# A change to a kernel

A Trainium2 kernel in raw Bass. Each change is traced through the code before it is run; then its result is given, and at the end why.

## The inputs

From the reference program:

~~~python
D_MODEL = 1024
BATCH = 1
SEQ = 256
DEPTH = 1
N_MEM = 256
EPS = 1e-6
MIX_WIDTH = D_MODEL
M_HEADS = 4
M_WIDTH = MIX_WIDTH // 2
M_DV = M_WIDTH // M_HEADS
M_DK = M_DV // 2
CONV_K = 4
CHUNK = 64
F_BIAS_LO = 3.0
F_BIAS_HI = 6.0
A_HEADS = 4
A_DV = 128
A_WIDTH = A_HEADS * A_DV
Q_LORA = 256
KV_LORA = 128
NOPE_DIM = 128
ROPE_DIM = 64
A_QK = NOPE_DIM + ROPE_DIM
ROPE_THETA = 10000.0
Q_BLOCK = 128
IN_SPLITS = (M_WIDTH, M_WIDTH, M_WIDTH, M_HEADS, M_HEADS, Q_LORA, KV_LORA, ROPE_DIM)
IN_COLS = sum(IN_SPLITS)
X_HEADS = 4
X_HD = 128
X_WIDTH = X_HEADS * X_HD
D_FF = 4 * D_MODEL
N_META = 16
ATT_HEADS = 8
ATT_KV_HEADS = 2
ATT_HEAD_DIM = 64
WINDOW = 128
WINDOW_CHUNKS = WINDOW // CHUNK
GLA_HEADS = 4
GLA_DK = 64
GLA_DV = 128
GLA_GATE_RANK = 16
GLA_GATE_TEMP = 16.0
D_FF_2 = 2816
ATT_Q = ATT_HEADS * ATT_HEAD_DIM
ATT_KV = ATT_KV_HEADS * ATT_HEAD_DIM
GLA_QK = GLA_HEADS * GLA_DK
GLA_V = GLA_HEADS * GLA_DV
_drawn_inputs = setup_inputs
def setup_inputs(seed=0):
    out = dict(first_inputs(seed))
    for name, value in second_inputs(seed + 1).items():
        if name != "x":
            out[name + "_2"] = value
    return out
def setup_inputs(seed=0):
    import zlib
    import numpy as np
    out = dict(_drawn_inputs(seed))
    spreads = {}
    factors = {'conv_b': 5.226,
     'b_igate': 64.0,
     'm_out_g': 7.969,
     'cq_norm_g': 5.137,
     'ckv_norm_g': 3.007,
     'qk_norm_q': 4.508,
     'qk_norm_k': 5.397,
     'a_out_g': 4.573,
     'norm_x_g': 8.0,
     'norm_mem_g': 8.0,
     'xq_norm_g': 8.0,
     'xk_norm_g': 8.0,
     'norm_ffn_g': 3.607,
     'ffn1_norm_2': 8.0,
     'mix_norm_2': 7.394,
     'gla_gate_b_2': 6.749,
     'gla_out_norm_2': 29.878,
     'att_sinks_2': 8.0,
     'ffn2_norm_2': 33.053}
    for name, (base, spread) in spreads.items():
        noise = np.random.default_rng([zlib.crc32(name.encode()), seed]).standard_normal(out[name].shape)
        drawn = base * np.exp(spread * noise) if base else spread * noise
        out[name] = __import__('jax').numpy.asarray(drawn.astype(out[name].dtype))
    for name, factor in factors.items():
        out[name] = (out[name] * factor).astype(out[name].dtype)
    return out
~~~

## The kernel

This version passes the check below. Parts that the changes do not touch are left out, as marked.

~~~python
from contextlib import ExitStack
import numpy as np
import concourse.bass as bass
from concourse import mybir
from concourse.alu_op_type import AluOpType as ALU
F32 = mybir.dt.float32
F32R = mybir.dt.float32r
I32 = mybir.dt.int32
ACT = mybir.ActivationFunctionType
AX = mybir.AxisListType.X
P = 128
D = 1024
EPS = 1e-6
T1 = 256
T2 = 272
NMETA = 16
# ... lines 17 to 20 left out
NRAW = 6
NHL = 4
SL = 4 * T2
# ... lines 24 to 44 left out
VEC = {}
# ... lines 46 to 52 left out
def constants():
# ... lines 54 to 67 left out
    for t in range(2):
# ... lines 69 to 76 left out
        d[:, o:o + len(keys)] = np.where(seen, dist, np.float32(1e33))
    put("dist", d)
    same = (r[:, None] // 64 == r[None, :] // 64) & (r[:, None] <= r[None, :])
    put("gmask", np.concatenate([same, same], 1).astype(np.float32))
    s = np.ones((1, T2), np.float32)
    s[0, 0] = 0
    s[0, 16::64] = 0
    put("scan", np.repeat(s, P, 0))
    inv = (np.float32(1.0) / (np.float32(10000.0) ** (np.arange(0, 64, 2, dtype=np.float32) / np.float32(64))))
    put("invf", np.concatenate([inv, inv, inv, inv]).astype(np.float32)[:, None])
    put("shift", np.repeat(np.float32([0, 0.25]), 64)[:, None])
    put("turn", np.repeat(np.float32([0, 0.25 * TWO_PI]), 64)[:, None])
    put("sign", np.concatenate([-np.ones(32), np.ones(32)]).astype(np.float32)[:, None])
    put("eps", np.full((P, 1), EPS, np.float32))
    put("one", np.ones((P, 1), np.float32))
    sel = np.zeros((4, 512), np.float32)
    for h in range(4):
        sel[h, 128 * h:128 * h + 128] = 1
    put("sel", sel)
# ... lines 96 to 112 stand in the diff
        self.count, self.value, self.known, self.sems = {}, {}, None, {}
    def up(self, name, *keys, by=1):
        n = self.count.get(name, 0) + by
        self.count[name] = n
        for key in keys:
            self.value[name, key] = n
        return self.sems.get(name), by
    def at(self, name, key):
        return self.sems.get(name), 1 if self.known is None else self.known[name, key]
# ... lines 122 to 127 left out
class Gemm:
    def __init__(self, K, groups, order=None, lead=0, plain=0):
        self.K, self.groups, self.lead, self.plain = K, groups, lead, plain
        self.numbers = list(range(K // P))
        self.by_place = order or self.numbers
    def width(self, g):
        return sum(c for _, _, _, c in self.groups[g][0])
    def units(self, g):
        per = min(self.K // P, SLOT // self.width(g))
        order = self.numbers if g < self.plain else self.by_place
        first = [[k] for k in order[:self.lead]]
        return first + [order[i:i + per] for i in range(self.lead, len(order), per)]
def columns(w, n, width=512, r0=0):
    per = width // P
    return [([(w, r0, width * g, width)], [(128 * j, 128, per * g + j) for j in range(per)])
            for g in range(n // width)]
# ... lines 144 to 148 left out
    return [([(w, 0, c, 512)], [(128 * j, 128, (n, j0 + j)) for j in range(4)]) for n, j0, c in named]
def same_place(n):
    pairs = [(8 * i + j, 8 * i + j + 4) for i in range((n + 7) // 8) for j in range(4) if 8 * i + j + 4 < n]
# ... lines 152 to 159 stand in the diff
    "memv": Gemm(D, [([("wkv_x", 0, 512, 512)], [(128 * j, 128, ("mv", j)) for j in range(4)])]),
    "uq": Gemm(256, [([("w_uq", 0, 384 * g, 384)],
                      [(192 * h, 128, ("qn", 2 * g + h)) for h in range(2)]
                      + [(192 * h + 128, 64, ("qr", 2 * g + h)) for h in range(2)]) for g in range(2)]),
    "ukv": Gemm(128, [([("w_ukv", 0, 0, 1024)], [(256 * h, 128, ("kn", h)) for h in range(4)])]),
    "w_out": Gemm(D, columns("w_out", D), OUT_ORDER),
    "wq_x": Gemm(D, columns("wq_x", 512)),
    "wo_x": Gemm(512, columns("wo_x", D)),
    "ff1a": Gemm(D, [([("w_ff1", 0, 512 * g, 512)], [(128 * j, 128, 4 * g + j) for j in range(4)])
                     for g in range(4)]),
    "ff1b": Gemm(D, [([("w_ff1", 0, 2048 + 512 * g, 512)], [(128 * j, 128, 4 * g + j) for j in range(4)])
                     for g in range(4)]),
    "ff2a": Gemm(2048, columns("w_ff2", D)),
    "ff2b": Gemm(2048, columns("w_ff2", D, r0=2048)),
    "sw1": Gemm(D, swiglu_columns("ffn1_w_gate_2", "ffn1_w_up_2"), same_place(8), plain=1),
    "dn1": Gemm(FF2, columns("ffn1_w_down_2", D), same_place(22)),
    "in2": Gemm(D, [([("w_in_2", 0, 2304, 16), ("w_in_2", 0, 768, 256)],
# ... lines 177 to 180 left out
    "gvr": Gemm(D, wide("w_in_2", (("gv", 0, 1280), ("gr", 0, 1792))), same_place(8), plain=1),
    "gab": Gemm(D, wide("w_in_2", (("ga", 0, 2320), ("ga", 4, 2832), ("gb", 0, 3344), ("gb", 4, 3856))), same_place(8)),
    "branch": Gemm(512, [([(n, 0, 512 * g, 512)], [(128 * j, 128, (kind, 4 * g + j)) for j in range(4)])
                         for g in range(2) for n, kind in (("w_branch_att_2", "a"), ("w_branch_gla_2", "b"))]),
    "out2": Gemm(D, columns("w_out_2", D)),
    "sw2": Gemm(D, swiglu_columns("ffn2_w_gate_2", "ffn2_w_up_2")),
# ... lines 187 to 192 stand in the diff
    "sw1": lambda tag: tag[1] if tag[0] == "u" else None, "sw2": lambda tag: tag[1] if tag[0] == "u" else None,
    "branch": lambda tag: tag[1] if tag[0] == "b" else None,
}
def first_columns(name, g, i):
    ks, width = GEMM[name].units(g)[i], GEMM[name].width(g)
    skew = {"sw1": 0, "dn1": 0, "in2": g == 2, "gvr": g, "gab": 1}.get(name)
    at, shift = [], 0
    for n, k in enumerate(ks):
        while skew is not None and (n * width // 16 + shift - k - skew) % 4:
            shift += 1
        at.append(n * width + 16 * shift)
# ... lines 204 to 206 left out
def split_blocks(parts, half, name, g, i):
    at, width = first_columns(name, g, i), GEMM[name].width(g)
    step = at[1] - at[0] if len(at) > 1 else width
    assert all(a == at[0] + n * step for n, a in enumerate(at)) and at[0] + len(at) * step <= PITCH
    return parts[:, half, at[0]:at[0] + len(at) * step].rearrange("p (k c) -> p k c", c=step)[:, :, 0:width]
def streamed_after(name, k):
    if name in ("small", "uv", "o"):
        return [("first_split", k)]
# ... lines 215 to 227 left out
class Plan:
    def __init__(self):
        self.steps, self.loads, self.did = [], [], set()
        self.unit, self.half, self.half_before, self.unit_last = {}, {}, {}, {}
# ... lines 232 to 258 left out
        self.unit[name, g, i] = v
# ... lines 260 to 263 left out
    def gemm(self, name, parts=None):
        gm, late = GEMM[name], None
        for g, (_, tiles) in enumerate(gm.groups):
            if parts is not None and g not in parts:
                continue
            units = gm.units(g)
            for i in range(len(units)):
                for k in units[i]:
# ... lines 272 to 276 left out
                for j, (_, _, tag) in enumerate(tiles):
                    if i == 0:
                        yield from self.until(banks=1)
                        self.take("gemm", name, tag)
                    self.step("tile", name, g, i, j)
# ... lines 282 to 288 stand in the diff
                        if name == "o":
                            yield from self.until(("mem_split", 7))
                        if name == "memk":
                            yield from self.until(("rope", "k"), ("latent_split", 2))
                        if name == "w_out":
                            yield from self.until(("evac", "o", 0, 3), ("rstd_sum", "mem"))
# ... lines 295 to 298 left out
                        self.step("evac", name, g, j)
# ... lines 300 to 309 left out
        for _ in range(n):
# ... lines 311 to 335 left out
    def rstd(self, tag, *after):
# ... lines 337 to 343 left out
    def norm(self, tag, after, scaled=True):
        n = 1 if tag == "kr" else 2
        if tag in ("kr", "qr"):
            yield from self.until(("zeroed", "squares"))
        for i in range(n):
            yield from self.until(*after(i))
            self.step("norm_square", tag, i)
            yield True
        for i in range(n):
            yield from self.until(banks=1)
            self.take("norm", tag, i)
            self.step("norm_sum", tag, i)
            yield True
        for i in range(n):
            self.step("norm_rs", tag, i)
            self.leave("norm", tag, i)
            yield True
            if scaled:
                self.step("scaled", tag, i)
                yield True
# ... lines 364 to 395 left out
    def first_block(self):
        self.weave({
# ... lines 398 to 405 left out
            "W": self.gemm("w_out"), "x": self.rstd("x", ("evac", "w_out", 1, 3)), "Q": self.gemm("wq_x"),
            "k": self.norm("kx", lambda i: [("evac", "memk", 0, 2 * i + 1), ("y_split", "mla", 3),
                                           ("y_split", "mlstm", 3)]),
            "l": self.norm("qx", lambda i: [("evac", "wq_x", 0, 2 * i + 1), ("y_split", "mla", 3)]),
# ... lines 410 to 420 left out
    def swiglu(self, i):
        sw = self.gemm(f"sw{i}")
        self.run(sw, 12)
        self.run(self.rstd(f"f{i}"))
        self.run(sw)
        self.run(self.gemm(f"dn{i}"))
# ... lines 427 to 432 stand in the diff
    def zeros(self):
        for name in ("gates", "squares", "key", "queries", "mlstm"):
            self.step("zeroed", name)
            yield True
    def first_squares(self):
        for k in range(8):
            yield from self.until(("first_split", k))
            self.step("first_square", k)
            yield True
        yield from self.rstd("mix")
# ... lines 443 to 448 left out
    def mem_splits(self):
# ... lines 450 to 454 left out
        yield from self.rstd("mem")
    def mem_values(self):
        for i in range(2):
            yield from self.single("mem_turned", i, after=[("evac", "memv", 0, 3), ("y_split", "mlstm", 3)],
                                   banks=1)
    def mla_latent(self):
        yield from self.until(("evac", "small", 0, 1), ("evac", "small", 0, 2), ("evac", "small", 0, 3))
        self.step("latent_square")
        yield True
        yield from self.until(banks=1)
# ... lines 465 to 469 left out
        yield True
        for i in range(3):
# ... lines 472 to 478 stand in the diff
    def mla_products(self):
        yield from self.gemm("uq")
# ... lines 481 to 483 left out
        for j in range(4):
# ... lines 485 to 487 left out
            self.step("evac", "ukv", 0, j)
# ... lines 489 to 509 left out
        before = [("scores", tag, h - 1)] * (h >= 1) + [("turn", tag, h - 2)] * (h >= 2)
# ... lines 511 to 564 left out
        yield from self.until(banks=1)
# ... lines 566 to 588 left out
        before = [("mlstm_scores", h - 1)] * (h >= 1) + [("mlstm_values", h - 2)] * (h >= 2)
# ... lines 590 to 602 left out
        yield from self.until(banks=2)
# ... lines 604 to 631 left out
        for _ in range(4):
# ... lines 633 to 673 left out
        before = [("window_scores", h - 1)] * (h >= 1) + [("window_turn", h - 2)] * (h >= 2)
# ... lines 675 to 706 left out
        for kind in ("ga", "gb"):
# ... lines 708 to 713 left out
def views(t):
    def S(i, a=0, b=SL, rows=P):
        return t["S"][0:rows, i * SL + a:i * SL + b]
    def cst(name, rows=P, a=0, b=None):
        o, w = CST[name]
        return t["cst"][0:rows, o + a:o + (w if b is None else b)]
    def vec(name, i=0, rows=P):
        o, _ = VEC[name]
        return t["vec"][0:rows, o + i:o + i + 1]
    return S, cst, vec
def norm_tiles(t, tag):
    S, _, _ = views(t)
# ... lines 726 to 740 left out
def attention_tiles(t, tag):
    S, _, _ = views(t)
# ... lines 743 to 751 left out
    at = SL * (k // 4) + n * (k % 4) if name in ("Y", "YL") else n * k
# ... lines 753 to 767 left out
def pe_program(e, t, plan, ev):
    at, up = ev.at, ev.up
    S, cst, vec = views(t)
    ident = cst("ident")
    GT = t["GT"]
# ... lines 773 to 867 left out
    def tile(name, g, i, j):
        gm = GEMM[name]
        units = gm.units(g)
        v, width = plan.unit[name, g, i], gm.width(g)
# ... lines 872 to 879 left out
        ps = bank(use) if i == 0 else t["ps"][plan.bank[use]]
        over, freed = i == len(units) - 1, j == len(gm.groups[g][1]) - 1
        for n, k in enumerate(units[i]):
# ... lines 883 to 892 left out
        keys = [("tile", name, tag)] * over + [("unit", v)] * freed
# ... lines 894 to 896 left out
            keys = [("tile", name, tag)]
        if keys:
# ... lines 899 to 905 stand in the diff
            e.wait_ge(*at("in_early", 0))
# ... lines 907 to 915 stand in the diff
            return
        e.wait_ge(*at("sum", (tag, 7)))
        e.matmul(pb, cst("ones"), t["ACC"][:, 0:n], start=True, stop=True).then_inc(*up("rstd_sum", tag))
    def norm_sum(tag, i):
        rows, sq = norm_tiles(t, tag)[3:5]
        a, z = norm_part(t, tag, i)
        pb = bank(("norm", tag, i))[:, 0:z - a]
        if rows < P:
            e.wait_ge(*at("in_cst", 0))
        e.wait_ge(*at("norm_square", (tag, i)))
        e.matmul(pb, cst("ones" if rows == P else "ones64"), sq[:, a:z], start=True, stop=True).then_inc(
# ... lines 927 to 933 left out
    def latent_values(i):
        v = plan.unit["ukv", 0, 0]
        half = plan.half[v]
        wh, wl = (rows4(t[n][:, a, 0:1024])[:, :, 128:256] for n, a in (("wh", half), ("wl", low_half(half))))
        ps = bank(("latent_values", i))
# ... lines 939 to 943 left out
    def scores(tag, h):
        pairs, _, _, n0, _ = attention_tiles(t, tag)
        ps = bank(("scores", tag, h))
        if tag == "mla":
            e.wait_ge(*at("scaled", ("qn", 1)))
            e.wait_ge(*at("scaled", ("kn", 1)))
            e.wait_ge(*at("rope", "q"))
            e.wait_ge(*at("rope", "k"))
        else:
            e.wait_ge(*at("scaled", ("qx", h // 2)))
            e.wait_ge(*at("scaled", ("kx", 1)))
# ... lines 955 to 959 left out
    def turn(tag, h):
        _, _, _, n0, blocks = attention_tiles(t, tag)
        pr = t["PR"][:, h % 2, 0:n0 + 256]
        ps = bank(("turn", tag, h))
# ... lines 964 to 967 left out
    def values(tag, h):
        _, V, _, _, _ = attention_tiles(t, tag)
        PT = t["PT"][:, h % 2]
        ps = bank(("values", tag, h))
# ... lines 972 to 983 left out
    def gate_sums():
# ... lines 985 to 987 left out
        e.matmul(pf, cst("ident", P, 4, 8), GT[:, 0, :], start=True, stop=True).then_inc(*up("gate_sums", 0))
# ... lines 989 to 1007 left out
        ps = bank(("mlstm_qk", h, 0))[:, 0:256]
# ... lines 1009 to 1020 left out
        ps = bank(("mlstm_scores", h, 1))
# ... lines 1022 to 1105 left out
        ps, o = bank(("window_scores", h)), T2 * (2 * (h // 4) + h % 2)
# ... lines 1107 to 1115 left out
        ps = bank(("window_turn", h, 0))
# ... lines 1117 to 1120 left out
        ps = bank(("window_turn", h, 1))
# ... lines 1122 to 1127 left out
        ps = bank(use) if h % 2 == 0 else t["ps"][plan.bank[use]]
# ... lines 1129 to 1149 left out
def unit_parts(t, plan, v):
    name, g, i = plan.loads[v]
    nk, width = len(GEMM[name].units(g)[i]), GEMM[name].width(g)
    raw = t["raw"][:, v % NRAW, 0:nk * width].rearrange("p (k c) -> p k c", k=nk)
    half = plan.half[v]
    return raw, split_blocks(t["wh"], half, name, g, i), split_blocks(t["wl"], low_half(half), name, g, i)
def act_program(e, t, plan, ev):
    at, up = ev.at, ev.up
    S, cst, vec = views(t)
    X, G, ACC, GT = t["X"], t["G"], t["ACC"], t["GT"]
    G4 = lambda i: GT[0:4, i, :]
    MEM = t["S"][:, 11 * SL:11 * SL + 2048]
# ... lines 1162 to 1168 left out
    def silu_tables():
        tables("silu_and_others")
    def split(v):
        if v >= len(plan.loads):
            return
        raw, wh, _ = unit_parts(t, plan, v)
        e.wait_ge(*at(f"raw{v % NRAW}", v))
        if plan.half_before[v] is not None:
            e.wait_ge(*at("gemm", ("unit", plan.half_before[v])))
# ... lines 1178 to 1184 stand in the diff
                e.wait_ge(*at("rstd_sum", SUM_BEFORE[stage]))
            e.activation(ACC[:, 0:n], src, ACT.Square).then_inc(*up("square", (stage, k)))
        else:
            if k >= 3:
                e.wait_ge(*at("sum", (stage, k - 2)))
# ... lines 1190 to 1195 stand in the diff
            if k == k0:
                e.wait_ge(*at(f"in_x{i}", 0))
        e.activation(part(t, "U", k, T1), X[:, k, NMETA:T2], ACT.Identity,
                     scale=vec("gmix", k)).then_inc(*up("u_hi", ("mix", k)))
    def first_square(k):
        square("mix", k, X[:, k, NMETA:T2])
    def rstd(tag):
        exp_tables()
        n = T2 if tag in ("f1", "mix2") else T1
        out = (t["RM"] if tag == "mem" else t["RS"])[:, 0:n]
        pb = t["ps"][plan.bank["rstd", tag]][:, 0:n]
# ... lines 1207 to 1215 left out
        elif tag in ("mix2", "fin"):
            e.wait_ge(*at("evacuated", ({"mix2": "sw1", "fin": "sw2"}[tag], ("u", 21))))
        elif tag == "f2":
            e.wait_ge(*at("evacuated", ("gab", ("gb", 7))))
        e.activation(out, pb, ACT.Ln, scale=1.0 / D, bias=cst("eps")).then_inc(*up("rstd_ln", tag))
        e.wait_ge(*at("rstd_ln", tag))
        e.activation(out, out, ACT.Exp, scale=-0.5).then_inc(*up("rstd", tag))
# ... lines 1223 to 1227 left out
    def mem_split(k):
        src = MEM[:, 256 * k:256 * k + 256]
        e.wait_ge(*at("in_mem", 0))
        e.activation(part(t, "H", k, T1), src, ACT.Identity, scale=vec("gmem", k)).then_inc(*up("mem_hi", k))
        square("mem", k, src)
    def evac(name, g, j):
        gm = GEMM[name]
        tag = gm.groups[g][1][j][2]
        if name in ("uq", "ukv"):
# ... lines 1237 to 1239 left out
            dst = {"qn": S(2), "qr": S(3), "kn": S(4)}[kind][0:m, 256 * h:256 * h + 256]
            e.wait_ge(*at("gemm", ("tile", name, tag)))
            e.activation(dst, ps[0:m, 0:256], ACT.Copy).then_inc(*up("latent_copied", (name, tag)))
        elif name in ("w_out", "wo_x", "ff2b", "dn1", "out2", "dn2"):
# ... lines 1244 to 1249 left out
            if stage == "f1" and k == 0:
                e.wait_ge(*at("in_meta", 0))
# ... lines 1252 to 1272 left out
        elif name in ("sw1", "sw2"):
            kind, n = tag
            i, T = 2 + n % 4, T2 if name == "sw1" else T1
            e.wait_ge(*at("evacuated", (name, tag)))
            if kind == "g":
                silu_tables()
                e.activation(S(i, T2, T2 + T), S(i, 0, T), ACT.Silu).then_inc(*up("silu", (name, n)))
            else:
                if n == 0:
                    e.wait_ge(*at("gemm", ("end", "ff2b" if name == "sw1" else "out2")))
                e.activation(part(t, "H", n, T), S(i, 2 * T2, 2 * T2 + T), ACT.Copy).then_inc(*up("h_hi", (name, n)))
# ... lines 1284 to 1289 left out
    def norm_square(tag, i):
        src, _, _, rows, sq, _ = norm_tiles(t, tag)
        a, z = norm_part(t, tag, i)
        if tag == "kr":
            e.wait_ge(*at("evacuated", ("small", "kr")))
# ... lines 1295 to 1315 left out
        e.activation(sq[0:rows, a:z], src[:, a:z], ACT.Square).then_inc(*up("norm_square", (tag, i)))
    def norm_rs(tag, i):
        _, _, dim, rows, _, rs = norm_tiles(t, tag)
# ... lines 1319 to 1322 left out
        e.activation(rs[0:rows, a:z], pb, ACT.Ln, scale=1.0 / dim, bias=cst("eps", rows)).then_inc(
            *up("norm_ln", (tag, i)))
        e.wait_ge(*at("norm_ln", (tag, i)))
        e.activation(rs[0:rows, a:z], rs[0:rows, a:z], ACT.Exp, scale=-0.5).then_inc(*up("norm_rs", (tag, i)))
# ... lines 1327 to 1339 left out
    def latent_square():
        e.wait_ge(*at("evacuated", ("small", "ckv")))
# ... lines 1342 to 1355 left out
        ps = t["ps"][plan.bank["latent_values", i]]
        e.wait_ge(*at("gemm", ("latent_v", i)))
        e.activation(S(5, 512 * i, 512 * i + 512), ps[:, :], ACT.Copy).then_inc(*up("latent_v", i))
    def scores_exp(tag, h):
        _, _, _, n0, _ = attention_tiles(t, tag)
# ... lines 1361 to 1375 left out
    def turn_read(tag, h):
        _, _, _, n0, _ = attention_tiles(t, tag)
        ps = t["ps"][plan.bank["turn", tag, h]]
# ... lines 1379 to 1382 left out
    def values_read(tag, h):
        _, _, out, _, _ = attention_tiles(t, tag)
        ps = t["ps"][plan.bank["values", tag, h]]
# ... lines 1386 to 1414 left out
        ps = t["ps"][plan.bank["mlstm_qk", h, 0]]
# ... lines 1416 to 1508 left out
        ps = t["ps"][plan.bank["window_turn", h, 0]]
# ... lines 1510 to 1513 left out
        ps = t["ps"][plan.bank["window_turn", h, 1]]
        e.wait_ge(*at("window_turn", (h, 1)))
        e.activation(t["PTM"][0:16, c, 0:256], ps[0:16, 0:256], ACT.Copy).then_inc(*up("window_turned", (h, 1)))
    def branch_gates(kind, i):
        a = (5 if kind == "ga" else 7) * SL + 1024 * i
        g = t["S"][:, a:a + 1024]
# ... lines 1520 to 1527 stand in the diff
        "turn_read": turn_read, "values_read": values_read, "gate_logs": gate_logs,
        "gate_columns_read": gate_columns_read, "conv_silu": conv_silu, "v_turned_read": v_turned_read,
# ... lines 1530 to 1539 left out
def dve_program(e, t, plan, ev):
    at, up = ev.at, ev.up
    S, cst, vec = views(t)
    X, G, ACC, GT, RS = (t[n] for n in ("X", "G", "ACC", "GT", "RS"))
    G4 = lambda i: GT[0:4, i, :]
    MEM = t["S"][:, 11 * SL:11 * SL + 2048]
    def split(v):
        if v >= len(plan.loads):
            return
        raw, wh, wl = unit_parts(t, plan, v)
        e.wait_ge(*at("w_hi", v))
        e.tensor_tensor(wl, raw, wh.bitcast(F32), ALU.subtract).then_inc(*up("w_lo", v))
    def zeroed(what):
        if what == "start":
            e.memset(t["RM"][:, :], 0.0).then_inc(*up("zeroed", "warm"))
        elif what == "gates":
            e.memset(GT[:, :, :], 0.0).then_inc(*up("zeroed", "gates"))
        elif what == "squares":
            e.memset(t["SY3"][64:128, 0:1024], 0.0).then_inc(*up("zeroed", "squares"))
        elif what == "key":
            e.memset(t["S"][64:128, SL + 512:SL + 768], 0.0).then_inc(*up("zeroed", "key"))
        elif what == "queries":
            e.memset(t["S"][64:128, 3 * SL:3 * SL + 1024], 0.0).then_inc(*up("zeroed", "queries"))
# ... lines 1563 to 1573 left out
    def first_split(k):
        hi = part(t, "U", k, T1)
        e.wait_ge(*at("u_hi", ("mix", k)))
# ... lines 1577 to 1583 stand in the diff
        e.wait_ge(*at("square", (stage, k)))
        if k >= 2:
            e.wait_ge(*at("sum", (stage, k - 1)))
        e.tensor_tensor(acc, acc, G[:, k % 2, 0:n], ALU.add).then_inc(*up("sum", (stage, k)))
    def first_square(k):
# ... lines 1589 to 1628 left out
    def low_and_square(name, k):
        stage = SPLIT_INTO[name]
        if stage != "fin":
            n = T2 if stage in ("f1", "mix2") else T1
            if k == 0:
                e.wait_ge(*at("gemm", ("end", {"x": "o", "ffn": "wq_x", "f1": "ff1b", "mix2": "sw1",
                                               "f2": "gab"}[stage])))
                if stage == "f1":
                    e.wait_ge(*at("in_meta", 0))
            e.wait_ge(*at("evacuated", (name, k)))
            e.wait_ge(*at("u_hi", (stage, k)))
            e.scalar_tensor_tensor(part(t, "UL", k, n), X[:, k, T2 - n:T2], vec(GAIN[stage], k),
# ... lines 1641 to 1643 left out
    def evac(name, g, j):
        gm = GEMM[name]
        off, m, tag = gm.groups[g][1][j]
        done = (name, tag)
        if name in ("uq", "ukv"):
            return
# ... lines 1650 to 1658 stand in the diff
            dst = {"u": t["UR"][:, n, 3:259], "v": S(10, 256 * n, 256 * n + 256),
                   "o": S(11, 256 * n, 256 * n + 256)}[kind]
            e.wait_ge(*at("rstd", "mix"))
            if kind == "o":
                e.wait_ge(*at("square", ("mem", 7)))
                e.wait_ge(*at("mem_lo", 7))
            e.tensor_tensor(dst, ps[:, 0:T1], RS[:, 0:T1], ALU.mult).then_inc(*up("evacuated", done))
        elif name in ("memk", "memv"):
            kind, n = tag
            e.wait_ge(*at("rstd", "mem"))
# ... lines 1669 to 1672 left out
            dst = S(0 if kind == "mk" else 12, 256 * n, 256 * n + 256)
            e.tensor_tensor(dst, ps[:, 0:T1], t["RM"][:, 0:T1], ALU.mult).then_inc(*up("evacuated", done))
        elif name == "wq_x":
            if tag == 0:
                e.wait_ge(*at("rstd", "x"))
                e.wait_ge(*at("y_hi", ("mla", 3)))
            e.tensor_tensor(S(5, 256 * tag, 256 * tag + 256), ps[:, 0:T1], RS[:, 0:T1], ALU.mult).then_inc(
                *up("evacuated", done))
        elif name in ("ff1a", "ff1b"):
            if tag == 0 and name == "ff1a":
                e.wait_ge(*at("rstd", "ffn"))
# ... lines 1684 to 1690 left out
            e.scalar_tensor_tensor(S(i, 0, T1), ps[:, 0:T1], 0.0, RS[:, 0:T1], ALU.max, ALU.mult).then_inc(
                *up("evacuated", done))
        elif name in ("w_out", "wo_x", "ff2a", "ff2b", "dn1", "out2", "dn2"):
            T = T2 if name == "dn1" else T1
            xs = X[:, tag, T2 - T:T2]
            if name not in ("dn1", "out2", "dn2"):
                e.tensor_tensor(xs, ps[:, 0:T], xs, ALU.add).then_inc(*up("evacuated", done))
            else:
                e.scalar_tensor_tensor(xs, ps[:, 0:T], 0.5, xs, ALU.mult, ALU.add).then_inc(*up("evacuated", done))
# ... lines 1700 to 1705 left out
        elif name in ("sw1", "sw2"):
            kind, n = tag
            i, T = 2 + n % 4, T2 if name == "sw1" else T1
            g_, a = S(i, 0, T), S(i, 2 * T2, 2 * T2 + T)
            if kind == "g":
                if n == 0:
                    e.wait_ge(*at("rstd", "f" + name[2]))
# ... lines 1713 to 1718 left out
                e.tensor_tensor(g_, ps[:, 0:T], RS[:, 0:T], ALU.mult).then_inc(*up("evacuated", done))
            else:
                e.wait_ge(*at("silu", (name, n)))
                e.tensor_tensor(g_, S(i, T2, T2 + T), RS[:, 0:T], ALU.mult).then_inc(*up("silu_scaled", (name, n)))
                e.wait_ge(*at("silu_scaled", (name, n)))
                e.tensor_tensor(a, ps[:, 0:T], g_, ALU.mult).then_inc(*up("evacuated", done))
        elif name in ("in2", "gvr", "gab"):
            kind, n = tag
            if name == "in2" and tag == ("gl", 0):
                e.wait_ge(*at("rstd", "mix2"))
# ... lines 1729 to 1738 left out
            T = T1 if kind in NO_META else T2
            dst = {"aq": S(0), "gq": S(2), "gk": S(2, 2 * T2, 4 * T2), "gv": S(3), "gr": S(4),
                   "av": t["AVT"], "gl": G[0:16, 0, :], "ga": t["S"][:, 5 * SL:7 * SL],
                   "gb": t["S"][:, 7 * SL:9 * SL]}[kind][:, T * n:T * n + T]
            e.tensor_tensor(dst, ps[0:m, 0:T], RS[0:m, T2 - T:T2], ALU.mult).then_inc(*up("evacuated", done))
# ... lines 1744 to 1756 left out
                e.scalar_tensor_tensor(d, gate, 1.0, ps[:, 0:T1], ALU.add, ALU.mult).then_inc(*up("evacuated", done))
                return
            e.wait_ge(*at("gates_tanh", ("gb", n // 4)))
            e.scalar_tensor_tensor(d2, gate, 1.0, ps[:, 0:T1], ALU.add, ALU.mult).then_inc(*up("evacuated", done))
            e.wait_ge(*at("evacuated", done))
            e.tensor_tensor(d3, d, d2, ALU.add).then_inc(*up("branch_sum", n))
    def hidden_low(name, n):
        e.wait_ge(*at("h_hi", (name, n)))
        if name in ("ff1a", "ff1b"):
            full, T = S(2 + n % 4, T2, T2 + T1), T1
        elif name in ("sw1", "sw2"):
            T = T2 if name == "sw1" else T1
            full = S(2 + n % 4, 2 * T2, 2 * T2 + T)
        else:
            full, T = S(n % 4, 2 * T2, 2 * T2 + T1), T1
        e.tensor_tensor(part(t, "HLO", n, T), full, part(t, "H", n, T).bitcast(F32), ALU.subtract).then_inc(*up("h_lo", (name, n)))
    def scaled(tag, i):
        x, _, _, rows, _, rs = norm_tiles(t, tag)
# ... lines 1775 to 1777 left out
        e.scalar_tensor_tensor(x[:, a:z], x[:, a:z], gain, rs[0:rows, a:z], ALU.mult, ALU.mult).then_inc(
# ... lines 1779 to 1793 left out
    def rope(what):
        KR, T3, KRO, QR = S(0, 768, 1024, 64), t["SY3"], S(1, 512, 768, 64), S(3)
        if what == "k":
            e.wait_ge(*at("norm_rs", ("kr", 0)))
            e.scalar_tensor_tensor(KR, KR, vec("kr", 0, 64), t["PR"][0:64, 0, 0:256], ALU.mult, ALU.mult).then_inc(
                *up("scaled", ("kr", 0)))
            e.wait_ge(*at("scaled", ("kr", 0)))
# ... lines 1801 to 1810 left out
        e.wait_ge(*at("scaled", ("qr", 1)))
# ... lines 1812 to 1851 left out
    def scores_max(tag, h):
        _, _, _, n0, _ = attention_tiles(t, tag)
        wid, c = n0 + 256, h % 2
        ps = t["ps"][plan.bank["scores", tag, h]]
# ... lines 1856 to 1871 left out
    def probabilities(tag, h):
        _, _, _, n0, _ = attention_tiles(t, tag)
# ... lines 1874 to 1881 left out
    def gate_sums():
        e.wait_ge(*at("evacuated", ("small", "g")))
        e.tensor_scalar(GT[0:8, 0, :], GT[0:8, 0, :], vec("bg", 0, 8), None, ALU.add).then_inc(*up("gates", "biased"))
    def gate_sums_read():
        pf = t["ps"][plan.bank["gate_sums", 0]][0:4, 0:256]
        e.wait_ge(*at("gate_sums", 0))
        e.tensor_copy(GT[0:4, 1, :], pf).then_inc(*up("gates", "f"))
        e.wait_ge(*at("gates", "f"))
        e.scalar_tensor_tensor(G4(2), G4(1), -1.0, G4(1), ALU.mult, ALU.min).then_inc(*up("gates", "negative"))
    def gate_scans():
# ... lines 1892 to 1894 left out
        e.tensor_tensor_scan(G4(1), cst("ones", 4, 0, 1).to_broadcast([4, 256]), G4(5), 0.0, ALU.mult,
                             ALU.add).then_inc(*up("gates", "sum"))
        e.wait_ge(*at("gates", "sum"))
# ... lines 1898 to 1921 left out
        ps = t["ps"][plan.bank["mlstm_qk", h, 0]]
# ... lines 1923 to 1938 left out
        ps = t["ps"][plan.bank["mlstm_scores", h, 1]]
# ... lines 1940 to 1968 left out
            e.tensor_scalar(Z[:, T2 * i:T2 * i + T2], t["ps"][plan.bank["gla_logits", i]][:, 0:T2], vec("glab", i),
                            None, ALU.add).then_inc(*up("gla_z", i))
# ... lines 1971 to 2041 left out
        ps = t["ps"][plan.bank["window_scores", h]]
# ... lines 2043 to 2066 left out
    def store():
        e.wait_ge(*at("rstd", "fin"))
        e.wait_ge(*at("gained", 3))
        e.tensor_tensor(X[:, 0:4, NMETA:T2], rows4(S(8, 0, 1024)),
                        RS[:, 0:T1].rearrange("p (h c) -> p h c", h=1).to_broadcast([P, 4, T1]), ALU.mult).then_inc(
            *up("final", 3))
        for k in range(4, 8):
            e.scalar_tensor_tensor(X[:, k, NMETA:T2], X[:, k, NMETA:T2], vec("gfin", k), RS[:, 0:T1], ALU.mult,
                                   ALU.mult).then_inc(*up("final", k))
    stages = {
        "split": split, "zeroed": zeroed, "zeroed_again": zeroed_again, "first_split": first_split, "first_square": first_square, "angles": angles,
        "rotary_tables": rotary_tables, "mem_split": mem_split, "evac": evac, "hidden_low": hidden_low,
        "scaled": scaled, "latent_square": latent_square, "latent_split": latent_split, "rope": rope,
# ... lines 2080 to 2085 left out
        "gla_intra_read": gla_intra_read, "window_v_turned": window_v_turned, "window_biased": window_biased,
        "window_probabilities": window_probabilities, "store": store,
    }
# ... lines 2089 to 2094 stand in the diff
    def unit(v):
        name, g, i = plan.loads[v]
        gm, s = GEMM[name], v % NRAW
        ks, width = gm.units(g)[i], gm.width(g)
        nk, off = len(ks), 0
        if v >= NRAW:
            e.wait_ge(*at("w_lo", v - NRAW))
        parts = gm.groups[g][0]
        for n, (w, r0, c0, c) in enumerate(parts):
            apart = ks[1] - ks[0] if nk > 1 else 1
            src = t[w][r0:r0 + gm.K, c0:c0 + c].rearrange("(k p) c -> p k c", p=P)[:, ks[0]:ks[-1] + 1:apart, :]
            dst = t["raw"][:, s, 0:nk * width].rearrange("p (k c) -> p k c", k=nk)[:, :, off:off + c]
            e.dma_start(dst, src).then_inc(*up(f"raw{s}", *([v] if n == len(parts) - 1 else []), by=16))
# ... lines 2108 to 2127 stand in the diff
            e.wait_ge(*at("mlstm_log", (3, 1)))
            e.wait_ge(*at("scores_masked", 3))
            e.wait_ge(*at("mlstm_sums", 3))
            e.dma_start(cst[:, OVER:OVER + NLATE], t["d_cst"][:, NCST:NCST + NLATE]).then_inc(
                *up("in_late", 0, by=16))
# ... lines 2133 to 2144 stand in the diff
def build(nc, aps, out):
    with ExitStack() as ctx:
        def sb(name, shape, dt=F32):
            return ctx.enter_context(nc.sbuf_tensor(name, shape, dt))
# ... lines 2149 to 2161 left out
        t["X"] = sb("X", [P, 8, T2])
# ... lines 2163 to 2171 left out
        t["S"] = sb("S", [P, 13 * SL])
        t["raw"] = sb("raw", [P, NRAW, SLOT])
        t["RS"] = sb("RS", [P, T2])
# ... lines 2175 to 2201 left out
        at = nc.sbuf_base
# ... lines 2203 to 2206 left out
        t["ps"] = [ctx.enter_context(nc.psum_tensor(f"ps{i}", [P, 512], F32)) for i in range(8)]
        plan, ev = Plan(), Events()
        for program in (pe_program, act_program, dve_program, sp_program):
            program(Counting(), t, plan, ev)
        ev.known, ev.count = ev.value, {}
        ev.sems = {n: ctx.enter_context(nc.semaphore(f"s_{n}")) for n in sorted({n for n, _ in ev.known})}
        block = ctx.enter_context(nc.Block())
        @block.sync
        def _(e):
            sp_program(e, t, plan, ev)
        @block.tensor
        def _(e):
            pe_program(e, t, plan, ev)
        @block.scalar
        def _(e):
            act_program(e, t, plan, ev)
        @block.vector
        def _(e):
            dve_program(e, t, plan, ev)
def kernel(**inputs):
    import concourse.bacc as _bacc
    from concourse.bass_utils import run_bass_kernel_spmd as _run
    g = {k: np.asarray(v) for k, v in inputs.items()}
    vec = np.zeros((P, NVEC), np.float32)
# ... lines 2231 to 2236 stand in the diff
    put("gx", tiles(g["norm_x_g"]))
    put("gmem", tiles(g["norm_mem_g"]))
    put("gffn", tiles(g["norm_ffn_g"]))
# ... lines 2240 to 2245 left out
    put("convw", g["conv_w"][0].reshape(4, 4, P).transpose(2, 1, 0).reshape(P, 16))
# ... lines 2247 to 2252 left out
    put("kr", g["qk_norm_k"][0, 128:, None])
# ... lines 2254 to 2256 left out
    put("glao", tiles(g["gla_out_norm_2"]))
    put("bg", np.concatenate([g["b_igate"][0], g["b_fgate"][0]])[:, None])
# ... lines 2259 to 2266 stand in the diff
    arrays["d_glagw"] = np.concatenate([g["gla_gate_w_2"][0], np.zeros((P - 16, 256), np.float32)])
    for name in WEIGHTS:
        arrays[name] = np.ascontiguousarray(g[name][0])
# ... lines 2270 to 2276 stand in the diff
~~~

## The check

Each version is built for the chip and then run in the instruction-level simulator with its race detector on. The run must end, and the outputs must be finite and agree with the reference within bounds. A version can fail by a data race, a semaphore race, a deadlock, NaN or inf, wrong values, a read of memory that it has not written, or a refusal by the build. The simulator fills memory that was never written with NaN and refuses most reads of bytes that still belong to an earlier tile.

## Change 1, to the kernel above

~~~diff
--- before.py
+++ after.py
@@ -96,17 +96,10 @@
     return c
 OUT_ORDER = [4, 5, 6, 7, 0, 1, 2, 3]
 ORDER_1 = (
-    "zzzXzzsssXwYXYXYwXssXYsYswssssssYrXsssssssYXwYrYYrsssspfraMMMMsaffwffMwfffMffwfMMwfwffffbfwaafffapfw"
-    "fwfbfccbabcfcwcwcffpcfqwcMfdfeefoModqfwqqecceodowodoeodgdwdcocpeweocoqoqoodqqoecqqoqqqgqqqogqpwwpmm4"
-    "mg4emmmgmggwm5m454t5mgmmm54wm404w66401660m515m0w160065776012w701713n652732743n7567n2nnnnun7uuunn3ww2"
-    "1uu23uu123un2hu33huhhhnuhhhhhnnwnnWWwWWWWWwkWWWkWwWwkkkWWWWWWWWWWWWWWWkWQwwQwkWWWWwQQQQQQQQwQNxxQQQk"
-    "QQwlwlllllllAABNBABNABANCBADCABDCCDBABCDCABDCDOODwOOCCDDOOOOOOOOOwwwOOO"
+    ""
 )
 ORDER_2 = (
-    "vvvvwvvviiiviiwiiviwviiivvgaivvvviiiiiaiiiiiiiaiVwiwViVigVgiiiaiigiggigaiiigggaiiiiwiVwgwgVgaxa0garg"
-    "r0rrwrkkgrwrr0rkkrrwrArrg0qqAr00r1wppggw1qggqgqgq21gpxg2ggwp1qggw2ggppgpggw1q3gpB30wgw2ggg1gw3gg3ggt"
-    "gwtgggB24wwA1CA4gt3B2D53C5B2CD4534CDg46D5351o6o7465gggogogggg7gowo64g77woog5g6oo7gg67bo567ow7ooobbbb"
-    "bwbbbbwwbbwbbbbbbbbbbbbwbwwbbtbwbbbb"
+    ""
 )
 class Events:
     def __init__(self):
@@ -152,8 +145,8 @@
     order = [k for pair in pairs for k in pair]
     return order + [k for k in range(n) if k not in order]
 GEMM = {
-    "small": Gemm(D, [([("w_in", 0, 1536, 456)], [(0, 8, "g"), (8, 128, "cq0"), (136, 128, "cq1"), (264, 128, "ckv"),
-                                                  (392, 64, "kr")])], lead=2),
+    "small": Gemm(D, [([("d_small", 0, 0, 456)], [(384, 72, "kr"), (0, 128, "cq0"), (128, 128, "cq1"),
+                                                  (256, 128, "ckv")])], lead=2),
     "uv": Gemm(D, wide("w_in", (("u", 0, 0), ("v", 0, 512)))),
     "o": Gemm(D, wide("w_in", (("o", 0, 1024),))),
     "memk": Gemm(D, [([("wkv_x", 0, 0, 512)], [(128 * j, 128, ("mk", j)) for j in range(4)])]),
@@ -187,6 +180,7 @@
     "dn2": Gemm(FF2, columns("ffn2_w_down_2", D)),
 }
 FIRST = [(0, 1), (1, 1), (2, 2), (4, 2), (6, 2)]
+ON_ACT = 2
 NO_META = ("gq", "aq", "gr", "ga", "gb")
 HIDDEN = {
     "ff1a": lambda tag: tag, "ff1b": lambda tag: tag,
@@ -282,7 +276,7 @@
                     if j == len(tiles) - 1:
                         self.halves.append((self.half[v], v))
                     if i == len(units) - 1:
-                        if tag == "g":
+                        if tag == "kr":
                             yield from self.until(("zeroed", "gates"))
                         if name in RSTD:
                             yield from self.until(("rstd", RSTD[name]))
@@ -427,6 +421,7 @@
     def first_splits(self):
         self.step("zeroed", "start")
         self.step("warm")
+        yield True
         for k in range(8):
             self.step("first_split", k)
             yield True
@@ -472,7 +467,7 @@
             self.step("latent_split", i)
             yield True
     def key_rope(self):
-        yield from self.norm("kr", lambda i: [("evac", "small", 0, 4)], scaled=False)
+        yield from self.norm("kr", lambda i: [("evac", "small", 0, 0)], scaled=False)
         yield from self.until(("rotary_tables",))
         self.step("rope", "k")
         yield True
@@ -899,7 +894,7 @@
             mm.then_inc(*up("gemm", *keys))
     def warm():
         e.wait_ge(*at("zeroed", "warm"))
-        for _ in range(7):
+        for _ in range(6):
             e.matmul(t["ps"][7][:, 0:256], t["RM"][:, 0:128], t["RM"][:, 0:256], start=True, stop=True)
     def rstd_sum(tag):
         if tag == "mix":
@@ -907,9 +902,9 @@
         n = T2 if tag in ("f1", "mix2") else T1
         pb = bank(("rstd", tag))[:, 0:n]
         if tag == "fin":
-            e.wait_ge(*at("sum", (tag, 3)))
+            e.wait_ge(*at("sum", (tag, 4)))
             e.matmul(pb, cst("ones"), t["ACC"][:, 0:n], start=True, stop=False)
-            for k in range(4, 8):
+            for k in range(5, 8):
                 e.wait_ge(*at("square", (tag, k)))
                 mm = e.matmul(pb, cst("ones"), S(7, 256 * k - 1024, 256 * k - 768), start=False, stop=(k == 7))
             mm.then_inc(*up("rstd_sum", tag))
@@ -1178,7 +1173,7 @@
         e.activation(wh, raw, ACT.Copy).then_inc(*up("w_hi", v))
     def square(stage, k, src):
         n = src.shape[-1]
-        if stage == "fin" and k >= 4:
+        if stage == "fin" and k >= 5:
             e.activation(S(7, 256 * k - 1024, 256 * k - 768), src, ACT.Square).then_inc(*up("square", (stage, k)))
         elif k == 0:
             if stage in SUM_BEFORE:
@@ -1190,6 +1185,8 @@
             e.activation(G[:, k % 2, 0:n], src, ACT.Square).then_inc(*up("square", (stage, k)))
     def first_split(k):
         if k == 0:
+            for v in range(ON_ACT):
+                first_weights(e, t, plan, ev, v)
             silu_tables()
             e.wait_ge(*at("in_vec", 0))
         for i, (k0, _) in enumerate(FIRST):
@@ -1520,8 +1517,12 @@
         silu_tables()
         e.wait_ge(*at("evacuated", ("gab", (kind, 4 * i + 3))))
         e.activation(g, g, ACT.Tanh, scale=0.5).then_inc(*up("gates_tanh", (kind, i)))
+    def store():
+        for k in (5, 7):
+            e.wait_ge(*at("final", k))
+            e.dma_start(t["out"][:, k, :], X[:, k, NMETA:T2]).then_inc(*up("stored_act", k, by=16))
     stages = {
-        "split": split, "first_split": first_split, "first_square": first_square, "rstd": rstd,
+        "split": split, "first_split": first_split, "first_square": first_square, "rstd": rstd, "store": store,
         "rotary_tables": rotary_tables, "mem_split": mem_split, "evac": evac, "norm_square": norm_square,
         "norm_rs": norm_rs, "y_split": y_split, "latent_square": latent_square, "latent_rs": latent_rs,
         "latent_split": latent_split, "latent_values_read": latent_values_read, "scores_exp": scores_exp,
@@ -1577,7 +1578,7 @@
         e.scalar_tensor_tensor(part(t, "UL", k, T1), X[:, k, NMETA:T2], vec("gmix", k), hi.bitcast(F32), ALU.mult,
                                ALU.subtract).then_inc(*up("u_lo", ("mix", k)))
     def add_square(stage, k):
-        if k == 0 or stage == "fin" and k >= 4:
+        if k == 0 or stage == "fin" and k >= 5:
             return
         n = T2 if stage in ("f1", "mix2") else T1
         acc = ACC[:, 0:n]
@@ -1650,9 +1651,12 @@
         ps = t["ps"][plan.bank["gemm", name, tag]]
         e.wait_ge(*at("gemm", ("tile", name, tag)))
         if name == "small":
-            dst = {"g": GT[0:8, 0, :], "cq0": S(0, 0, 256), "cq1": S(0, 256, 512), "ckv": S(0, 512, 768),
-                   "kr": S(0, 768, 1024, 64)}[tag]
+            dst = {"cq0": S(0, 0, 256), "cq1": S(0, 256, 512), "ckv": S(0, 512, 768), "kr": S(0, 768, 1024, 64)}[tag]
             e.wait_ge(*at("rstd", "mix"))
+            if tag == "kr":
+                m = 64
+                e.tensor_tensor(GT[0:8, 0, :], ps[64:72, 0:T1], RS[64:72, 0:T1], ALU.mult).then_inc(
+                    *up("evacuated", ("small", "g")))
             e.tensor_tensor(dst, ps[0:m, 0:T1], RS[0:m, 0:T1], ALU.mult).then_inc(*up("evacuated", done))
         elif name in ("uv", "o"):
             kind, n = tag
@@ -2089,6 +2093,11 @@
     for name, *args in plan.steps:
         if name in stages:
             stages[name](*args)
+def first_weights(e, t, plan, ev, v):
+    name, g, i = plan.loads[v]
+    ks, width = GEMM[name].units(g)[i], GEMM[name].width(g)
+    dst = t["raw"][:, v, 0:len(ks) * width].rearrange("p (k c) -> p k c", c=width)
+    e.dma_start(dst, t["d_small"][:, ks[0]:ks[-1] + 1, :]).then_inc(*ev.up(f"raw{v}", v, by=16))
 def sp_program(e, t, plan, ev):
     at, up = ev.at, ev.up
     X, cst, wqk = t["X"], t["cst"], t["wqk"]
@@ -2108,20 +2117,16 @@
             off += c
     e.dma_start(t["vec"][:, :], t["d_vec"]).then_inc(*up("in_vec", 0, by=16))
     for i, (k, n) in enumerate(FIRST):
-        e.dma_start(X[:, k:k + n, NMETA:T2],
-                    t["d_x"][128 * k:128 * k + 128 * n, :].rearrange("(k p) s -> p k s", p=P)).then_inc(
-            *up(f"in_x{i}", 0, by=16))
-        if i < 4:
-            unit(i)
+        e.dma_start(X[:, k:k + n, NMETA:T2], t["d_x"][:, k:k + n, :]).then_inc(*up(f"in_x{i}", 0, by=16))
+        if i >= ON_ACT:
+            first_weights(e, t, plan, ev, i)
     e.dma_start(cst[:, 0:EARLY], t["d_cst"][:, 0:EARLY]).then_inc(*up("in_early", 0, by=16))
     e.dma_start(t["S"][:, SL + 768:SL + 1024].bitcast(I32), t["d_pos"].partition_broadcast(128)).then_inc(*up("in_pos", 0, by=16))
-    unit(4)
     unit(5)
     e.dma_start(cst[:, EARLY:NCST], t["d_cst"][:, EARLY:NCST]).then_inc(*up("in_cst", 0, by=16))
-    e.dma_start(t["S"][:, 11 * SL:11 * SL + 2048].rearrange("p (k s) -> p k s", k=8),
-                t["d_mem"].rearrange("(k p) s -> p k s", p=P)).then_inc(*up("in_mem", 0, by=16))
+    e.dma_start(t["S"][:, 11 * SL:11 * SL + 2048], t["d_mem"]).then_inc(*up("in_mem", 0, by=16))
     e.dma_start(wqk[:, :, :], t["d_wqk"].rearrange("d (h e) -> d h e", h=4)).then_inc(*up("in_wqk", 0, by=16))
-    e.dma_start(X[:, :, 0:NMETA], t["d_meta"].rearrange("(k p) s -> p k s", p=P)).then_inc(*up("in_meta", 0, by=16))
+    e.dma_start(X[:, :, 0:NMETA], t["d_meta"]).then_inc(*up("in_meta", 0, by=16))
     for v in range(6, len(plan.loads)):
         unit(v)
         if plan.loads[v] == ("ff1b", 0, 0):
@@ -2133,12 +2138,12 @@
             e.wait_ge(*at("mlstm_qk", 3))
             e.dma_start(t["glagw"][:, :], t["d_glagw"]).then_inc(*up("in_gg", 0, by=16))
     e.wait_ge(*at("final", 3))
-    e.dma_start(t["out"][0:512, :].rearrange("(k p) s -> p k s", p=P), X[:, 0:4, NMETA:T2]).then_inc(
-        *up("stored", 3, by=16))
-    for k in range(4, 8):
+    e.dma_start(t["out"][:, 0:4, :], X[:, 0:4, NMETA:T2]).then_inc(*up("stored", 3, by=16))
+    for k in (4, 6):
         e.wait_ge(*at("final", k))
-        e.dma_start(t["out"][128 * k:128 * k + 128, :], X[:, k, NMETA:T2]).then_inc(*up("stored", k, by=16))
-    e.wait_ge(*at("stored", 7))
+        e.dma_start(t["out"][:, k, :], X[:, k, NMETA:T2]).then_inc(*up("stored", k, by=16))
+    e.wait_ge(*at("stored", 6))
+    e.wait_ge(*at("stored_act", 7))
 WEIGHTS = ["w_in", "w_uq", "w_ukv", "w_out", "wq_x", "wkv_x", "wo_x", "w_ff1", "w_ff2", "ffn1_w_gate_2",
            "ffn1_w_up_2", "ffn1_w_down_2", "w_in_2", "w_branch_att_2", "w_branch_gla_2", "w_out_2",
            "ffn2_w_gate_2", "ffn2_w_up_2", "ffn2_w_down_2"]
@@ -2231,6 +2236,8 @@
     def put(name, a):
         o, _ = VEC[name]
         vec[:a.shape[0], o:o + a.shape[1]] = a
+    def rows(a):
+        return np.ascontiguousarray(a.reshape(8, P, -1).transpose(1, 0, 2))
     def tiles(a):
         return a.reshape(-1, P).T
     put("gmix", tiles(g["norm_mix_g"]))
@@ -2259,8 +2266,8 @@
     put("sink", np.repeat(g["att_sinks_2"], P, 0))
     arrays = {
         "d_cst": constants(), "d_vec": vec,
-        "d_x": np.ascontiguousarray(g["x"][0].T), "d_mem": np.ascontiguousarray(g["mem"][0].T),
-        "d_meta": np.ascontiguousarray(g["meta_tokens_2"].T), "d_pos": np.ascontiguousarray(g["positions"][0]),
+        "d_x": rows(g["x"][0].T), "d_mem": rows(g["mem"][0].T).reshape(P, 2048), "d_meta": rows(g["meta_tokens_2"].T),
+        "d_small": rows(np.concatenate([g["w_in"][0][:, 1544:1992], g["w_in"][0][:, 1536:1544]], 1)), "d_pos": np.ascontiguousarray(g["positions"][0]),
     }
     arrays["d_wqk"] = np.ascontiguousarray(
         np.concatenate([g["wq_m"][0], g["wk_m"][0]], -1).transpose(1, 0, 2).reshape(P, 512))
@@ -2270,7 +2277,7 @@
     nc = _bacc.Bacc("TRN2", target_bir_lowering=False, num_devices=1, dynamic_dma_scratch_size=1024)
     aps = {n: nc.dram_tensor(n, a.shape, mybir.dt.from_np(a.dtype), kind="ExternalInput").ap()
            for n, a in arrays.items()}
-    out = nc.dram_tensor("out_t", (D, T1), F32, kind="ExternalOutput").ap()
+    out = nc.dram_tensor("out_t", (P, 8, T1), F32, kind="ExternalOutput").ap()
     build(nc, aps, out)
     r = _run(nc, [arrays], core_ids=[0])
-    return np.ascontiguousarray(r.results[0]["out_t"].T)[None]
+    return np.ascontiguousarray(r.results[0]["out_t"].transpose(2, 1, 0).reshape(T1, D))[None]
~~~

### Trace

**1. The hunks in order.**
- `ORDER_1` and `ORDER_2` become empty strings.
- `GEMM["small"]` reads `d_small`. Its tiles become kr (72 wide), cq0, cq1 and ckv, and the constructor now ends `"ckv")])]),` where it ended `"kr")])], lead=2),`.
- `ON_ACT = 2` is new.
- The planner tests `tag == "kr"`. `first_splits` gains a `yield True`. `key_rope` follows evac index 0.
- `warm` does 6 matmuls. The fin sum boundary moves from 4 to 5 in PE, ACT and DVE.
- ACT `first_split` issues weight loads for v = 0 and 1. ACT gains `store` for k = 5 and 7 with semaphore `stored_act`.
- The DVE evac of kr also writes `GT[0:8, 0, :]`.
- `first_weights` is new. SP calls it for i = 2 to 4, then `unit(5)`.
- x, mem, meta and out take partition-major layouts. The host gains `rows` and `d_small`.

**2. Do the new columns land where the evacuations read?** `d_small` concatenates `w_in` columns 1544:1992 (448) and 1536:1544 (8), which gives 456. Old offsets were 8, 136, 264 and 392, so new ones are cq0 0, cq1 128, ckv 256, kr 384:448 and g 448:456. The tile `(384, 72, "kr")` puts kr in PSUM rows 0:64 and g in rows 64:72. The evac reads `ps[64:72, 0:T1]` and `RS[64:72, 0:T1]` into `GT[0:8, 0, :]`, then sets m = 64 for `S(0, 768, 1024, 64)`. The instruction has one PSUM and one SBUF input, starting at the same partition, so the hazard of two SBUF inputs in different quadrants does not arise. It still increments `("small", "g")`, on which `gate_sums` waits. The zeroing is guarded by `yield from self.until(("zeroed", "gates"))` under kr. These lines close the move.

**3. Evac indices.** `mla_latent` waits for evac 1, 2 and 3. These were cq0, cq1, ckv and remain so. `key_rope` moves from 4 to 0, which is kr. Both agree with the new tile list.

**4. The fin squares.** For k = 4, ACT now takes the `k >= 3` branch: it waits for sum (fin, 2), then writes `G[:, 0, 0:n]`. DVE's sum 2 was the last reader of G half 0, so the slot is free. DVE adds k = 4 after square 4 and sum 3. PE waits for sum (fin, 4), reads ACC, then adds k = 5, 6, 7 from `S(7, 256..)`, `S(7, 512..)` and `S(7, 768..)`. Every square from 0 to 7 is counted once.

**5. The stores.** SP writes 0:4, 4 and 6; ACT writes 5 and 7 after `at("final", k)`. SP's `stored` reaches 48 in total and `stored_act` reaches 32. SP waits for both totals, so all DMAs have landed. `out` is (P, 8, T1), and `transpose(2, 1, 0).reshape(T1, D)` gives column 128k + p. This is consistent.

**6. Semaphores shared by two issuers.** `raw0` and `raw1` get their first 16 from ACT and the next from SP's `unit(6)` and `unit(7)`. The counting pass runs ACT before SP, so v = 0 has value 16 and v = 6 has 32. `unit(6)` waits for `w_lo` of 0, which follows the wait on raw0. Increments of two in-flight DMAs therefore do not mix.

**7. How many units does "small" have now?** `units` computes `per = min(self.K // P, SLOT // self.width(g))` and `first = [[k] for k in order[:self.lead]]`. `SLOT` is left out, but it can be bounded. `ukv` has width 1024, and `raw[:, s, 0:nk * width]` must hold one k of it in a `[P, NRAW, SLOT]` buffer, so SLOT is at least 1024. Hence `per` is at least 1024 // 456 = 2.
- Before, with lead = 2 and per = 2: [0], [1], [2,3], [4,5], [6,7], which is five units. This matches `FIRST = [(0, 1), (1, 1), (2, 2), (4, 2), (6, 2)]`.
- After, with the default `lead=0`: [0,1], [2,3], [4,5], [6,7], which is four units. A larger SLOT gives fewer.

**8. Does anything still count on five?** ACT runs `for v in range(ON_ACT)`, v = 0 and 1. SP runs over FIRST, which still has five entries, with `if i >= ON_ACT: first_weights(e, t, plan, ev, i)`, so i = 2, 3, 4.
- v = 0: ks [0,1], width 456, dst `[P, 2, 456]`, src `d_small[:, 0:2, :]` = `[P, 2, 456]`. Shapes agree.
- v = 3, if the four small units come first: ks [6,7], the same shapes agree.
- v = 4: `plan.loads[4]` cannot be a unit of small, because at most four exist. Whatever order the planner takes, at least one of loads 0 to 4 belongs to another Gemm.

**9. What does that call build?** For a 512-wide unit such as `uv` or `memk` with per = 2, `width` is 512 and dst is `raw[:, 4, 0:1024]` viewed as `[P, 2, 512]`. The source is `t["d_small"][:, ks[0]:ks[-1] + 1, :]`, which always has 456 columns. The DMA would copy 2 × 456 elements into 2 × 512 places. For `uq` the width is 384, and for `ukv` 1024. No printed Gemm other than small takes 456. The mismatch is in the Python construction itself, in the counted or the real pass, and no schedule avoids it. Even if it were accepted, the bytes would be those of the wrong matrix.

**10. The empty orders.** The consumer is `weave`, whose lines are left out, so whether an empty string falls back to a default order cannot be settled. Step 8 does not depend on it: the bound of four units holds for every order. If the weave instead refused an empty order, that too would stop construction.

**11. Remaining places.** `rows` gives `[P, 8, n]`, and `d_mem` reshaped to (P, 2048) matches its destination. `d_meta` is `[P, 8, 16]`, which matches `X[:, :, 0:NMETA]`. `warm` only loses one matmul.

**12. Weighing.** The kr/g merge, the fin boundary and the split stores hold. The dropped `lead=2` leaves four small units where `FIRST` and `first_weights` still assume five. The fifth load pairs a 456-column source with a destination of another width. This is met while the instruction is being built, so a refusal by the build is expected first; wrong weights would be the result if it slipped through.

Verdict before the run: the build refuses it (chance of passing: 4 in 100).

### Result

The version deadlocked.

~~~text
DeadlockException: Deadlock detected!
simulate(): machine quiescent with 14 timeline(s) still parked — deadlock:
  Core 0: ACT waits for SP, SP waits for DVE, DVE waits for ACT.
  Core 0: ACT is stuck at I-9563 (Activation, kernel.py:1173): s_raw0 (Sem196) is 16 and must be >= 1056. SP I-88 (DMACopy, kernel.py:2116) would add 16, but SP is stuck at it; 64 more instructions would add to it.
  Core 0: SP is stuck at I-88 (DMACopy, kernel.py:2116): s_w_lo (Sem231) is 0 and must be >= 1. DVE I-11554 (TensorTensor, kernel.py:15
~~~

## Trying a fix

ACT waits in `split(0)` for `s_raw0` at 1056, with 16 there. SP's I-88 is the wait of `unit(6)` for `s_w_lo`, which needs that split. Step 6 read the values off the counting pass only. `ev.known` and `ev.value` are one dictionary, and `up` writes it again in the real pass, where `@block.sync` comes first: SP counts `raw0` from v = 6 up to 65 × 16 = 1040, then ACT's `first_weights` records v = 0 as 1056. `raw1` has the same slip; `stored_act` has its own name. The new ACT call set it off. A repair must build ACT before SP, as counted. Moving the sync block does so and leaves every other key's final value alone; a copied dictionary could change keys incremented twice.

~~~diff
--- before.py
+++ after.py
@@ -2217,7 +2217,4 @@
         ev.sems = {n: ctx.enter_context(nc.semaphore(f"s_{n}")) for n in sorted({n for n, _ in ev.known})}
         block = ctx.enter_context(nc.Block())
-        @block.sync
-        def _(e):
-            sp_program(e, t, plan, ev)
         @block.tensor
         def _(e):
@@ -2229,4 +2226,7 @@
         def _(e):
             dve_program(e, t, plan, ev)
+        @block.sync
+        def _(e):
+            sp_program(e, t, plan, ev)
 def kernel(**inputs):
     import concourse.bacc as _bacc
~~~

Both passes now run PE, ACT, DVE, SP, so v = 0 and v = 1 record 16, and v = 6 and v = 7 record 32. SP's load into slot 0 follows `w_lo` 0, hence ACT's wait, so the second increment cannot race the first. No space or count is added. The remaining risk is a second fault behind the early stop, such as the kr and g merge, the fin squares or the empty orders; those read sound where printed. Chance of passing: 77 in 100.

The patched version passed the check.

The pass confirms that building ACT before SP, as counted, ends the deadlock; the patched version was not run on a chip. The patch cures the fault and gives up no overlap or part of the change. `ev.known, ev.count = ev.value, {}` still shares one dictionary, so the cure rests on the block order. Building ACT before SP is one repair, not the only one as "must" has it: a copy of the counted dictionary would also give v = 0 its 16. "a copied dictionary could change keys incremented twice" and 32 for v = 6 and v = 7 lean on left-out lines.

## Why change 1 failed

The code decides this: the value that a wait reads must count the increments in the order in which they happen at run time, and `up` goes on writing the values that `at` reads, so an emitting pass that visits SP before ACT counts SP's later increments first. In the original kernel SP alone raised `raw{s}`, so the order of the engines did not matter to it. The threshold is emitted into the instruction, so a chip would wait for ever too (not run).

The trace in hindsight. Step 6 went wrong: "The counting pass runs ACT before SP, so v = 0 has value 16 and v = 6 has 32." That holds for the counting pass, but the step assumed that the counted values are what the emitted waits use.

Steps 8 and 9, and the forecast in step 12, are refuted as a build refusal, since the failing version reached the simulator. The patched version keeps `first_weights`, `FIRST` and the `small` entry unchanged and gives right values, so there is no wrong fifth load. The false start is in step 1, repeated or relied on in steps 7, 8, 10 and 12: the new `small` entry in the diff still ends with `lead=2`, so nothing was dropped. With `per` = 2 its units remain [0], [1], [2,3], [4,5], [6,7], five as before, which matches the five entries of `FIRST`. Step 10's possible refusal of empty orders did not occur either.

To carry over. When a change makes a second engine increment an existing semaphore, check that the value each wait reads counts the increments in the order in which they happen at run time. Where the table of known values is not a copy but still being written, the order in which the emitting pass visits the engines matters too.
